# A change to a kernel

A Trainium2 kernel in raw Bass for eight cores. Each change is traced through the code before it is run; then its result is given, and at the end why.

## The inputs

From the reference program:

~~~python
D_MODEL = 1024
BATCH = 8
SEQ = 2048
DEPTH = 2
DEC_BATCH = 128
DEC_SEQ = 1
A_WIDTH = D_MODEL * 3 // 8
A_DK = 64
A_DV = 64
A_HEADS = A_WIDTH // A_DK
B_WIDTH = D_MODEL * 3 // 8
B_DV = 64
B_HEADS = B_WIDTH // B_DV
B_DK = B_DV // 2
B_QK = B_HEADS * B_DK
GLA_RANK = 16
GLA_TAU = 16.0
C_WIDTH = D_MODEL - A_WIDTH - B_WIDTH
C_GROUP = 16
C_GROUPS = C_WIDTH // C_GROUP
C_STATE = 64
MIX_WIDTH = A_WIDTH + B_WIDTH + C_WIDTH
CHUNK = 64
NORM_EPS = 1e-6
IN_SIZES = (A_WIDTH, A_WIDTH, A_WIDTH, A_WIDTH, B_QK, B_QK, B_WIDTH, B_WIDTH, GLA_RANK, C_WIDTH, C_WIDTH)
IN_TOTAL = sum(IN_SIZES)
def setup_inputs(seed: int = 0) -> dict:
    key = jax.random.key(seed)
    ks = jax.random.split(key, 32)
    f32 = jnp.float32
    def nrm(k, shape, scale):
        return jax.random.normal(k, shape, f32) * scale
    log_dt = jax.random.uniform(ks[20], (DEPTH, C_GROUPS), f32,
                                minval=math.log(1e-3), maxval=math.log(1e-1))
    a_im = math.pi * jnp.arange(C_STATE, dtype=f32)
    return {
        'x_prompt': nrm(ks[0], (BATCH, SEQ, D_MODEL), 1.0),
        'x_sample': nrm(ks[1], (DEC_BATCH, DEC_SEQ, D_MODEL), 1.0),
        'state_hgrn': nrm(ks[2], (DEPTH, DEC_BATCH, A_HEADS, A_DK, A_DV), 0.5),
        'state_gla': nrm(ks[3], (DEPTH, DEC_BATCH, B_HEADS, B_DK, B_DV), 1.0),
        'state_s5_re': nrm(ks[4], (DEPTH, DEC_BATCH, C_GROUPS, C_STATE), 0.5),
        'state_s5_im': nrm(ks[5], (DEPTH, DEC_BATCH, C_GROUPS, C_STATE), 0.5),
        'norm_g': 1.0 + nrm(ks[6], (DEPTH, D_MODEL), 0.02),
        'w_in': nrm(ks[7], (DEPTH, D_MODEL, IN_TOTAL), D_MODEL ** -0.5),
        'hg_lb_logits': nrm(ks[8], (DEPTH, A_WIDTH), 0.5),
        'hg_norm_g': 1.0 + nrm(ks[9], (DEPTH, A_WIDTH), 0.02),
        'gla_w2': nrm(ks[10], (DEPTH, GLA_RANK, B_QK), GLA_RANK ** -0.5),
        'gla_b2': nrm(ks[11], (DEPTH, B_QK), 0.01),
        'gla_norm_g': 1.0 + nrm(ks[12], (DEPTH, B_WIDTH), 0.02),
        's5_A_re': -0.5 + nrm(ks[13], (DEPTH, C_GROUPS, C_STATE), 0.01),
        's5_A_im': a_im + nrm(ks[14], (DEPTH, C_GROUPS, C_STATE), 0.01),
        's5_B_re': nrm(ks[15], (DEPTH, C_GROUPS, C_STATE, C_GROUP), (2 * C_GROUP) ** -0.5),
        's5_B_im': nrm(ks[16], (DEPTH, C_GROUPS, C_STATE, C_GROUP), (2 * C_GROUP) ** -0.5),
        's5_C_re': nrm(ks[17], (DEPTH, C_GROUPS, C_GROUP, C_STATE), C_STATE ** -0.5),
        's5_C_im': nrm(ks[18], (DEPTH, C_GROUPS, C_GROUP, C_STATE), C_STATE ** -0.5),
        's5_D': nrm(ks[19], (DEPTH, C_WIDTH), 1.0),
        's5_log_dt': log_dt,
        's5_w_glu': nrm(ks[21], (DEPTH, C_WIDTH, C_WIDTH), C_WIDTH ** -0.5),
        's5_b_glu': nrm(ks[22], (DEPTH, C_WIDTH), 0.01),
        'w_out': nrm(ks[23], (DEPTH, MIX_WIDTH, D_MODEL), MIX_WIDTH ** -0.5),
        'final_norm_g': 1.0 + nrm(ks[24], (D_MODEL,), 0.02),
    }
~~~

## The kernel

This version passes the check below. Parts that the changes do not touch are left out, as marked.

~~~python
import math
import numpy as np
import ml_dtypes
from contextlib import ExitStack
import concourse.bass as bass
import concourse.mybir as mybir
from concourse.bass_utils import run_bass_kernel_spmd
F32 = mybir.dt.float32
BF16 = mybir.dt.bfloat16
I32 = mybir.dt.int32
AF = mybir.ActivationFunctionType
ALU = mybir.AluOpType
AX = mybir.AxisListType
NCORES = 8
D = 1024
INT = 3216
EPS = 1e-6
NT = 16
NP = NT // 2
NL = 2
# ... lines 21 to 24 left out
C_FA, C_QA, C_ZC, C_UC, C_IA, C_VB, C_ZA, C_ZB = 400, 784, 1168, 1424, 1680, 2064, 2448, 2832
COLS = np.concatenate([np.arange(a, b) for a, b in (
# ... lines 27 to 33 stand in the diff
               ("gain", 6), ("b2", 2), ("bglu", 2), ("Dc", 2), ("D4", 8), ("lbh0", 64), ("lbh1", 64), ("b2bh", 32)):
    PAR[_n] = (_o, _w)
# ... lines 36 to 54 left out
def bl(ap, n):
    sh = list(ap.shape)
    return ap.unsqueeze(len(sh)).broadcast_to(sh + [n])
def bm(ap, n):
    sh = list(ap.shape)
    return ap.unsqueeze(1).broadcast_to([sh[0], n] + sh[1:])
# ... lines 61 to 64 left out
def pair_at(p):
    for l in range(NL):
        if NP * l <= p - BUBBLE * l < NP * (l + 1):
            return p - BUBBLE * l
    return None
# ... lines 70 to 94 left out
def build():
    nc = bass.Bass("TRN2", target_bir_lowering=False, dynamic_dma_scratch_size=8192)
    es = ExitStack()
    with es:
        NTOK = NT * 128
        NTOT = NT * NL
# ... lines 101 to 108 left out
        xsm = din("xsm", [16, D])
# ... lines 110 to 132 left out
        y0s = dint("y0s", [16, D])
        def f32(name, shape):
            return es.enter_context(nc.sbuf_tensor(name, shape, F32))
# ... lines 136 to 141 left out
        nrow, krow, hsel, gsel = cf[:, 0:65], cf[:, 65:74], cf[:, 74:76], cf[0:96, 76:79]
# ... lines 143 to 157 left out
        lgp, GE1 = f32("lgp", [96, 512]), f32("GE1", [96, 512])
# ... lines 159 to 165 stand in the diff
        m1 = f32("m1", [128, 768])
        mixb = b16("mixb", [128, 768])
        mixT = b16("mixT", [128, NMT, 6, 128])
        U, Z = f32("U", [128, 5, 64]), f32("Z", [128, 5, 64])
        SHp, SGp = b16("SHp", [128, 3, 2, 64]), b16("SGp", [96, 2, 3, 64])
        c0, c1, nc1, lnc = (f32(n, [128, 3]) for n in ("c0", "c1", "nc1", "lnc"))
# ... lines 172 to 177 left out
        X = b16("X", [128, 2, 8, 64])
        V = f32("V", [128, 2, 8, 65])
        cw = f32("cw", [128, 2, 8])
        TT = f32("TT", [128, 2112])
# ... lines 182 to 195 left out
        sx_in, sxb, sx = TT[0:16, 0:1024], TT[0:16, 1024:1536].bitcast(BF16), TT[0:16, 1024:2048]
# ... lines 197 to 213 left out
        R, O, M, S = psum("pR", 1024), psum("pO", 1024), psum("pM"), psum("pS")
# ... lines 215 to 238 left out
        TAIL = (NP, NP)
        def tensor_program(pe):
            own = Own(s["pe_own"])
            freed = {k: (s["Wc"], 0) for k in ("A0", "A1", "M", "S", "R0", "R1", "O")}
            def weights_ready(P, n):
                if P % NP == 0:
                    pe.wait_ge(s["wsc"], 30 * (P // NP) + n)
# ... lines 246 to 307 left out
            def blk_T(T, n):
                P, c, a = T // 2, T % 2, BANK["T"][n]
                weights_ready(P, 24)
                pe.wait_ge(*freed["A%d" % a])
                for k in range(8):
                    i = pe.matmul(A[a][:, :], lhsT=hT[P % 2][:, k, c * 128:(c + 1) * 128], rhs=win[:, k, C_IA + 512 * n:C_IA + 512 * n + 512],
                                  start=(k == 0), stop=(k == 7))
                i.then_inc(s["T%d" % n], 1)
                freed["A%d" % a] = s["T%de" % n], T + 1
            def lg(P):
                pe.wait_ge(s["GLe"], 2 * P + 2)
                pe.wait_ge(s["w2l"], 16 * (P // NP + 1))
                pe.wait_ge(*freed["M"])
                for b in range(2):
                    i = pe.matmul(M[0:96, b * 256:(b + 1) * 256], lhsT=w2s[96:112, b * 96:(b + 1) * 96], rhs=rbT[96:112, :],
                                  tile_position=(96, 0))
                i.then_inc(s["lg"], 1)
                freed["M"] = s["lgx"], P + 1
# ... lines 326 to 336 left out
            def att_G(T):
                P, t = T // 2, slice(T % 2 * 128, T % 2 * 128 + 128)
                pe.wait_ge(s["Gk"], P + 1)
                pe.wait_ge(*freed["R0"])
                pe.wait_ge(*freed["R1"])
                for r, b in ((1, 0), (0, 0), (1, 1), (0, 1), (2, 0), (2, 1)):
                    if (r, b) == (2, 0):
                        i.then_inc(*own.up())
                        pe.wait_ge(*own.now())
                    o = (b * 512 + 256) if r == 2 else r * 512 + b * 128
                    p_ = slice(32 * r, 32 * r + 32)
                    i = pe.matmul(R[:, o:o + 128], lhsT=Gk[p_, b, t], rhs=Gq[p_, b, t], tile_position=(32 * r, 0))
                i.then_inc(s["Gat"], 1)
                freed["R0"] = freed["R1"] = s["Gm"], T + 1
# ... lines 351 to 403 left out
            def mix_transposes(T):
                pe.wait_ge(s["mix"], T + 1)
                pe.wait_ge(*freed["M"])
                for k in range(6):
                    i = pe.transpose(bf(M)[:, k * 128:(k + 1) * 128], mixb[:, k * 128:(k + 1) * 128], ident)
                i.then_inc(s["mxT"], 1)
                freed["M"] = s["mxe"], T + 1
# ... lines 411 to 420 left out
            def s5_out(Q, kc):
                pe.wait_ge(s["X"], Q + 1)
# ... lines 423 to 444 left out
            def out_proj(T, n):
                a = "A%d" % BANK["o"][n] if T % 2 else "R%d" % n
                if n == 0:
                    weights_ready(T // 2, 30)
                    pe.wait_ge(s["mxe"], T + 1)
                    pe.wait_ge(s["oc"], T // 4 + 1)
                pe.wait_ge(*freed[a])
                for k in range(8):
                    w = mixT[:, T % NMT, k, :] if k < 6 else oc[:, k - 6, (T % 4) * 128:(T % 4 + 1) * 128]
                    i = pe.matmul(OB(T, n), lhsT=w, rhs=wout[:, k, n * 512:(n + 1) * 512], start=(k == 0), stop=(k == 7))
                i.then_inc(s["o%d" % n], 1)
                freed[a] = s["r%d" % n], T + 1
# ... lines 457 to 522 left out
            def sample_out(l):
                pe.wait_ge(*dve_s.at("mix", l))
# ... lines 525 to 538 left out
            for i in range(-2, LAST + 1):
                Pm2, Pm1, P0, P1, P2 = (pair_at(i + d) for d in (-2, -1, 0, 1, 2))
                Qi = P0 // 2 if P0 is not None and P0 % 2 else None
                Qo = Pm1 // 2 if Pm1 is not None and Pm1 % 2 else None
                G = [i - pos(NP * l) for l in range(NL)]
# ... lines 544 to 546 left out
                if P0 is not None:
                    blk_T(2 * P0, 0)
# ... lines 549 to 567 stand in the diff
                    att_H(2 * P0 + 1)
                    k_transposes(2 * P0 + 1)
                if P2 is not None:
                    x_transposes(2 * P2)
                if P1 is not None:
                    blocks_FA(P1)
# ... lines 574 to 582 stand in the diff
                for l in range(NL):
                    if G[l] == 4:
                        sample_s5(l)
                if P1 is not None:
# ... lines 587 to 598 stand in the diff
                    elif G[l] == 4:
                        sample_y(l)
# ... lines 601 to 611 stand in the diff
                    if G[l] == 0:
                        tables_B(l)
                        tables_T(l)
                    elif G[l] == TAIL[l]:
                        sample_out(l)
        def scalar_program(a):
# ... lines 618 to 624 left out
            def tables_lb(l):
# ... lines 626 to 631 left out
                act(lnc[:, :], c1[:, :], AF.Ln).then_inc(*act_p.up("lnc"))
# ... lines 633 to 656 left out
            def square_x(T):
                a.wait_ge(s["ldx"], 16 * (T + 1))
                a.wait_ge(s["xT"], T)
                a.wait_ge(s["sqy"], max(0, T - T % 2 - NT - 8))
                act(xs[:, :], xin[:, :], AF.Square, accum_out=rs_x[:, 0:1]).then_inc(s["sqx"], 1)
            def move_hT(T):
# ... lines 663 to 665 left out
                act(hT[P % 2][:, :, c * 128:(c + 1) * 128], bf(A[BANK["x"]]).rearrange("p (k t) -> p k t", k=8), AF.Copy).then_inc(s["hT"], 1)
            def tanh_f(P, n):
                b = A[BANK["FA"][n]]
                a.wait_ge(s["FA"], 2 * P + n + 1)
                a.wait_ge(s["Hk"], P)
                act(thn[:, 512 * n:512 * n + (512, 256)[n]], b[:, 0:(512, 256)[n]], AF.Tanh, scale=-0.5).then_inc(s["thn"], 1)
            def move_G(P, n):
# ... lines 673 to 676 left out
                if n:
                    a.wait_ge(s["lg"], P)
                    i = act(rbT[96:112, :], b[96:112, 0:256], AF.Copy)
                i.then_inc(s["GLe"], 1)
            def move_k(T):
                a.wait_ge(s["kTr"], T + 1)
                a.wait_ge(s["st"], T)
                act(kt[:, :], bf(M)[:, 0:576], AF.Copy).then_inc(s["kt"], 1)
            def silu_q(P, n):
                b = A[BANK["QA"][n]]
                a.wait_ge(s["QA"], 2 * P + n + 1)
                a.wait_ge(s["Hq"], P)
                act(qs[:, 512 * n:512 * n + (512, 256)[n]], b[:, 0:(512, 256)[n]], AF.Silu).then_inc(s["qs"], 1)
            def move_ZU(P, n):
                Q, h = P // 2, P % 2
                a.wait_ge(s["ZU"], 2 * P + n + 1)
# ... lines 693 to 698 left out
            def move_T(T, n):
# ... lines 700 to 707 left out
                elif n == 1:
                    a.wait_ge(s["mix"], max(0, T - 1))
# ... lines 710 to 715 left out
            def square_o(T):
                a.wait_ge(s["oG"], T + 1)
                a.wait_ge(s["mix"], T)
                act(m1[:, :].rearrange("p (a b) -> p a b", a=2), o3(), AF.Square).then_inc(s["osq"], 1)
            def move_mix(T):
                a.wait_ge(s["mxT"], T + 1)
                a.wait_ge(s["o1"], max(0, T - NMT + 1))
                if T in (4, NT):
                    a.wait_ge(*dve_p.at("Gp", T // NT))
                    a.wait_ge(*pool_p.at("Cm", T // NT))
                act(mixT[:, T % NMT, :, :].rearrange("p k t -> p (k t)"), bf(M)[:, 0:768], AF.Copy).then_inc(s["mxe"], 1)
            def log_g(P):
                a.wait_ge(s["lg"], P + 1)
# ... lines 729 to 739 left out
                i.then_inc(s["lf"], 1)
# ... lines 741 to 747 stand in the diff
                    act(E1[:, j * 256:(j + 1) * 256], lf[:, j * 256:(j + 1) * 256], AF.Exp, bias=lnc[:, j:j + 1])
                act(dd[P % 2][:, 0, 0:3, :].rearrange("p j c -> p (j c)"), hs[:, :], AF.Exp)
                act(dd[P % 2][:, 1, 0:3, :].rearrange("p j c -> p (j c)"), lf[:, :].rearrange(ends, j=6)[:, :, 127], AF.Exp).then_inc(*own.up())
# ... lines 751 to 754 left out
                act(dd[P % 2][0:96, 0, 3:5, :].rearrange("p j c -> p (j c)"), gs[:, :], AF.Exp, scale=-1.0 / 16)
                act(dd[P % 2][0:96, 1, 3:5, :].rearrange("p j c -> p (j c)"), lgp[:, :].rearrange(ends, j=4)[:, :, 127], AF.Exp,
# ... lines 757 to 768 left out
            def square_y(T, nx):
                a.wait_ge(s["r1"], T + 1)
                a.wait_ge(s["r0"], T + 1)
                a.wait_ge(s["fin"], max(0, T - NT - 1))
                a.wait_ge(s["xT"], nx)
                a.wait_ge(s["sqy"], T - NT)
                act(xs[:, :], xr[T % 2][:, :], AF.Square, accum_out=rs_f[:, T % 2, 0:1]).then_inc(s["sqy"], 1)
            def sample_sq(l):
                a.wait_ge(s["ld_xs"], 16 * (2 * l + 1))
                act(sxb, sx_in, AF.Square, accum_out=ssm[0:16, 0:1]).then_inc(*act_s.up("sq"))
            def sample_hT(l):
                a.wait_ge(*pe_s.at("xT", l))
                act(hTs[:, :, :].rearrange("p k t -> p (k t)"), bf(A[0])[:, 0:128], AF.Copy).then_inc(*act_s.up("hT"))
            def sample_in(l):
                a.wait_ge(*pe_s.at("FA", l))
                act(TT[0:16, 0:384], A[1][0:16, 0:384], AF.Tanh, scale=-0.5).then_inc(*act_s.up("thn"))
                a.wait_ge(*pe_s.at("QA", l))
# ... lines 786 to 807 left out
            def sample_eG(l):
# ... lines 809 to 813 left out
                act(bhG[:, 0, 0:32], bhG[:, 0, 0:32], AF.Exp, scale=-1.0 / 16).then_inc(*act_s.up("eG"))
# ... lines 815 to 829 left out
            for i in range(-2, LAST + 1):
                Pm2, Pm1, P0, P1, P2 = (pair_at(i + d) for d in (-2, -1, 0, 1, 2))
                Qo = Pm1 // 2 if Pm1 is not None and Pm1 % 2 else None
                G = [i - pos(NP * l) for l in range(NL)]
# ... lines 834 to 841 left out
                if i == NP:
                    tables_lb(1)
                    silu_set()
# ... lines 845 to 855 stand in the diff
                    tables_lb(0)
# ... lines 857 to 859 left out
                        sample_sq(l)
# ... lines 861 to 866 stand in the diff
                if P2 is not None:
                    move_hT(2 * P2)
                if P1 is not None:
                    tanh_f(P1, 0)
                    tanh_f(P1, 1)
# ... lines 872 to 877 left out
                    tanh_glu(Qo, 1)
# ... lines 879 to 900 stand in the diff
                    tables_sin(0)
                lnexp_set()
# ... lines 903 to 918 stand in the diff
                        silu_set()
# ... lines 920 to 922 left out
                    elif G[l] == TAIL[l]:
# ... lines 924 to 926 left out
        def vector_program(v):
            own = Own(s["dve_own"])
            def serial(i):
                i.then_inc(*own.up())
                v.wait_ge(*own.now())
            def mul(out, x, y):
                return v.tensor_tensor(out=out, in0=x, in1=y, op=ALU.mult)
            def add(out, x, y):
                return v.tensor_tensor(out=out, in0=x, in1=y, op=ALU.add)
            def sub(out, x, y):
                return v.tensor_tensor(out=out, in0=x, in1=y, op=ALU.subtract)
# ... lines 938 to 1032 left out
            def tables_G(l, k0):
# ... lines 1034 to 1054 left out
                if k0:
                    v.memset(V[:, :, :, 0], 0.0).then_inc(*dve_p.up("Gp"))
            def tables_D(l):
                v.wait_ge(*act_p.at("Tm3", l))
                D4 = pv(l, "D4")
                for g in range(4):
                    p_, c_ = slice(32 * g, 32 * g + 32), slice(32 * (3 - g), 32 * (3 - g) + 32)
                    mul(ygf[p_, 0:256].rearrange("p (q e) -> p q e", q=8), bl(D4[p_, :], 32), bm(ident[p_, p_], 8)).then_inc(s["D4"], 1)
# ... lines 1063 to 1076 left out
            def scans(P):
# ... lines 1078 to 1082 left out
                v.tensor_tensor_scan(out=lf[:, :], data0=hmask, data1=lf[:, :], initial=0.0, op0=ALU.mult, op1=ALU.add).then_inc(s["Hb"], 1)
                v.wait_ge(s["lgp"], P + 1)
                serial(v.tensor_reduce(out=gs[:, :], in_=g3[:, :, 0:64], axis=AX.X, op=ALU.add))
                serial(sub(g3[:, :, 0], g3[:, :, 0], gs[:, :]))
                v.tensor_tensor_scan(out=lgp[:, :], data0=hmask[0:96, 0:512], data1=lgp[:, :], initial=0.0, op0=ALU.mult, op1=ALU.add).then_inc(s["Gb"], 1)
            def qk_tilde(P):
# ... lines 1089 to 1093 left out
                stt(Hk[:, :, :].rearrange(fl), thn[:, :], 1.0, lf[:, :], ALU.add, ALU.mult).then_inc(s["Hk"], 1)
                v.wait_ge(s["GE"], P + 1)
                v.wait_ge(s["oG"], 2 * P)
# ... lines 1097 to 1128 stand in the diff
                v.wait_ge(s["oH"], T)
                for p_, t_ in ((slice(0, 128), slice(64, 128)), (slice(0, 64), slice(0, 64))):
                    n = p_.stop
                    i = mul(attH[p_, :, :, t_], R4[p_, :, :, t_], tri[p_, t_].unsqueeze(1).unsqueeze(2).broadcast_to([n, 2, 3, 64]))
                i.then_inc(s["Hm"], 1)
            def mask_G(T):
# ... lines 1135 to 1137 left out
                for p_, t_ in ((slice(0, 128), slice(64, 128)), (slice(0, 64), slice(0, 64))):
                    n = p_.stop
                    i = mul(attG[p_, :, :, t_], R4[p_, :, :, t_], tri[p_, t_].unsqueeze(1).unsqueeze(2).broadcast_to([n, 2, 3, 64]))
                i.then_inc(s["Gm"], 1)
            def reduce_o(T):
                v.wait_ge(s["osq"], T + 1)
                v.wait_ge(s["rs"], T)
                v.tensor_reduce(out=rs_h[:, 0, :], in_=m1[:, :].rearrange("p (h v) -> p h v", h=12), axis=AX.X,
                                op=ALU.add).then_inc(s["ms"], 1)
            def mix(T):
                v.wait_ge(s["rs"], T + 1)
                v.wait_ge(s["mxT"], T)
                o4 = O[:, :].rearrange("p (a b) -> p a b", a=2)[:, :, 0:384].rearrange("p a (h v) -> p a h v", h=6)
                r3 = rs_h[:, 1, :].rearrange("p (a h) -> p a h", a=2)
                mul(m1[:, :].rearrange("p (a h v) -> p a h v", a=2, h=6), o4, bl(r3, 64)).then_inc(s["mx1"], 1)
                v.wait_ge(s["mx1"], T + 1)
                v.wait_ge(s["T2e"], T + 1)
                if T % NT == 0:
                    v.wait_ge(*pool_p.at("Cm", T // NT))
                mul(mixb[:, :], m1[:, :], sg[:, T % 2, :]).then_inc(s["mix"], 1)
            def s5_e(Q, ri):
                l, n = Q // 4, Q % 4
                v.wait_ge(s["Wc"], 2 * Q + ri + 1)
                if ri == 0:
                    if n == 0 and l:
                        v.wait_ge(s["ss_y"], 16)
# ... lines 1164 to 1170 left out
            def s5_scan(Q):
# ... lines 1172 to 1174 left out
                sub(V[:, 0, :, 1:65], w[0], w[3])
                serial(add(V[:, 1, :, 1:65], w[1], w[2]))
                for ri in range(2):
                    z = V[:, ri, :, :].rearrange("p q n -> p (q n)")
                    i = v.tensor_tensor_scan(out=z, data0=zmask, data1=z, initial=0.0, op0=ALU.mult, op1=ALU.add)
                serial(i)
                for ri in range(2):
                    i = mul(TP[ri].rearrange("p (e n) -> p e n", e=2), bm(V[:, ri, :, :].rearrange("p q n -> p (q n)"), 2),
                            F2[:, :, :, :].rearrange("p e q n -> p e (q n)"))
                serial(i)
                v.wait_ge(s["yq"], 2 * Q)
                v.wait_ge(s["oc"], Q)
                sub(X[:, 0, :, :], x[0][:, :, 0:64], x[3][:, :, 0:64])
                add(X[:, 1, :, :], x[1][:, :, 0:64], x[2][:, :, 0:64]).then_inc(s["X"], 1)
                sub(V[:, 0, :, 0], x[0][:, :, 64], x[3][:, :, 64])
                serial(add(V[:, 1, :, 0], x[1][:, :, 64], x[2][:, :, 64]))
                if Q % 4 == 3:
                    if Q > 4:
                        v.wait_ge(s["st_xf"], 16)
                    v.tensor_copy(out=cw[:, :, :], in_=V[:, :, :, 0]).then_inc(s["cw"], 1)
            def s5_gate(Q, kc):
                v.wait_ge(s["th"], 2 * Q + kc + 1)
                serial(stt(th, th, 1.0, yg[:, kc, :], ALU.add, ALU.mult))
# ... lines 1198 to 1200 left out
            def residual(T):
                v.wait_ge(s["ldr%d" % (T % 2)], 16 * (T // 2 + 1))
                for n in range(2):
                    v.wait_ge(s["o%d" % n], T + 1)
                    x_ = xr[T % 2][:, n * 512:(n + 1) * 512]
                    add(x_, x_, OB(T, n)).then_inc(s["r%d" % n], 1)
            def final(T):
                v.wait_ge(s["rsy"], T - NT + 1)
                serial(scale(rs_f[:, T % 2, 2:3], rs_f[:, T % 2, 1:2], D ** 0.5))
                stt(xr[T % 2][:, :], xr[T % 2][:, :], rs_f[:, T % 2, 2:3], gfr[:, :], ALU.mult, ALU.mult).then_inc(s["fin"], 1)
            def sample_xs(l):
                v.wait_ge(*pool_s.at("rstd", l))
                scale2(sxb, sx_in, ssm[0:16, 2:3], D ** 0.5).then_inc(*dve_s.up("xs"))
            def sample_keys(l):
                v.wait_ge(s["ldb"], 16 * 7 * (l + 1))
                serial(mul(bhH[:, 0, :], bhH[:, 0, :], c1h[:, :]))
                add(bhH[:, 3, :], bhH[:, 0, :], c1h[:, :]).then_inc(*dve_s.up("hk"))
                v.wait_ge(*dve_s.at("hk", l))
                serial(sub(bhH[:, 0, :], c0h[:, :], bhH[:, 0, :]))
                add(bhG[:, 0, 0:32], bhG[:, 0, 0:32], b2h[:, :]).then_inc(*dve_s.up("gz"))
                scale(bhG[:, 1, 0:32], bhG[:, 1, 0:32], 32 ** -0.5).then_inc(*dve_s.up("gq"))
            def sample_read(l, k):
# ... lines 1223 to 1225 left out
                v.tensor_reduce(out=o_, in_=KV[k % 2].rearrange("p (k v) -> p v k", k=8), axis=AX.X, op=ALU.add).then_inc(*dve_s.up("R%d" % k))
# ... lines 1227 to 1229 left out
                if part == (7, 3)[m]:
                    serial(mul(ob[:, 2, :], ob[:, m, :], ob[:, m, :]))
                    v.tensor_reduce(out=ssm[0:96, 3 + m:4 + m], in_=ob[:, 2, :], axis=AX.X, op=ALU.add).then_inc(*dve_s.up("ms%d" % m))
# ... lines 1233 to 1235 left out
            def sample_s5(l):
# ... lines 1237 to 1248 left out
                add(x1[:, 1], xt[:, 0], Bu[:, 1]).then_inc(*dve_s.up("x1"))
# ... lines 1250 to 1260 left out
            def sample_mix(l):
                v.wait_ge(s["ldo"], 32 * (l + 1))
                mul(sgs[:, :], so_, sgs[:, :]).then_inc(*dve_s.up("mix"))
            def sample_res(l):
                v.wait_ge(s["ld_xs"], 32 * (l + 1))
                for n in range(2):
                    v.wait_ge(*pe_s.at("o%d" % n, l))
                    x_ = sx[:, n * 512:(n + 1) * 512]
                    add(x_, x_, A[n][0:16, :]).then_inc(*dve_s.up("r%d" % n))
# ... lines 1270 to 1281 left out
            for i in range(-2, LAST + 1):
                Pm2, Pm1, P0, P1 = (pair_at(i + d) for d in (-2, -1, 0, 1))
                Qi = P0 // 2 if P0 is not None and P0 % 2 else None
                Qo = Pm1 // 2 if Pm1 is not None and Pm1 % 2 else None
                G = [i - pos(NP * l) for l in range(NL)]
# ... lines 1287 to 1293 left out
                    tables_B(0)
# ... lines 1295 to 1300 stand in the diff
                if P0 is not None:
# ... lines 1302 to 1307 stand in the diff
                    elif G[l] == 5:
                        sample_read(l, 5)
                    elif G[l] == 7:
# ... lines 1311 to 1369 left out
                if P1 is not None:
                    scans(P1)
# ... lines 1372 to 1374 left out
                if Pm2 is not None:
                    residual(2 * Pm2 + 1)
                if i == NP:
                    tables_B(1)
                for l in range(NL):
                    if G[l] == 4:
                        sample_read(l, 4)
                    elif G[l] == 6:
# ... lines 1383 to 1392 stand in the diff
                        sample_keys(l)
                    elif g == 7:
# ... lines 1395 to 1397 left out
                    elif g == TAIL[l]:
# ... lines 1399 to 1404 left out
                if i == NP - 1:
                    scale_win(1, 0)
# ... lines 1407 to 1412 stand in the diff
                i.then_inc(*own.up())
                p.wait_ge(*own.now())
            def power(out, x, n):
                r, c = x.shape
                serial(p.tensor_scalar(out=x, in0=x, scalar1=n * EPS, scalar2=None, op0=ALU.add))
                return p.tensor_tensor(out=out, in0=x, in1=mhalf[0:r, 0:c], op=ALU.pow)
            def weights_in(l, c):
                p.wait_ge(s[("FA", "ZU", "T2")[c]], NT * l)
# ... lines 1421 to 1425 left out
            def weights_out(l):
                p.wait_ge(s["o1"], NT * l)
# ... lines 1428 to 1431 left out
            def weights_gate(l):
                p.wait_ge(s["lg"], NP * l)
# ... lines 1434 to 1441 left out
            def tables_C(l):
# ... lines 1443 to 1448 stand in the diff
                Cr, Ci = (pv(l, n).rearrange("p (q c) -> p q c", q=8) for n in ("Cr", "Ci"))
                a_, b_ = (t.rearrange(k16, k=3, q=8) for t in PT)
                sh = [128, 3, 8, 16]
                for k0 in (0, 3, 6):
                    for ri, (Pa, Xa, Pb, Xb) in enumerate(((Pr3, Cr, ni3, Ci), (nr3, Ci, ni3, Cr))):
                        p.tensor_tensor(out=a_, in0=Pa[:, k0:k0 + 3, :].unsqueeze(3).broadcast_to(sh), in1=Xa.unsqueeze(1).broadcast_to(sh),
                                        op=ALU.mult)
                        serial(p.tensor_tensor(out=b_, in0=Pb[:, k0:k0 + 3, :].unsqueeze(3).broadcast_to(sh),
                                               in1=Xb.unsqueeze(1).broadcast_to(sh), op=ALU.mult))
                        for h in range(2):
                            p_ = slice(64 * h, 64 * h + 64)
                            i = p.tensor_tensor(out=Cm[p_, ri, :, k0:k0 + 3, 16 * h:16 * h + 16].rearrange("p q k c -> p k q c"), in0=a_[p_], in1=b_[p_], op=ALU.add)
# ... lines 1461 to 1464 left out
            def sample_state(l, k):
# ... lines 1466 to 1473 left out
                if k == 8:
                    p.wait_ge(*act_s.at("eG", l))
                if k > 1:
                    p.wait_ge(*dve_s.at("R%d" % (k - 2), l))
                if k % 6 == 0:
                    p.wait_ge(s["X"], 4 * l + 2 + k // 6)
# ... lines 1480 to 1482 left out
                p.tensor_tensor(out=S0, in0=S0, in1=KV[k % 2], op=ALU.add).then_inc(*pool_s.up("S%d" % k))
                p.wait_ge(*pool_s.at("S%d" % k, l))
                p.tensor_tensor(out=K3, in0=S03, in1=bl(b[:, q_, ks], 64), op=ALU.mult).then_inc(*pool_s.up("P%d" % k))
# ... lines 1486 to 1494 left out
            def rstd_y(T):
                p.wait_ge(s["sqy"], T - NT + 1)
                power(rs_f[:, T % 2, 1:2], rs_f[:, T % 2, 0:1], D).then_inc(s["rsy"], 1)
# ... lines 1498 to 1505 left out
            for i in range(-2, LAST + 1):
                Pm2, P0, P2 = (pair_at(i + d) for d in (-2, 0, 2))
# ... lines 1508 to 1535 left out
                if P2 is not None:
                    scale_x(2 * P2 + 1)
# ... lines 1538 to 1546 left out
                    if G[l] == -1:
                        tables_C(l)
# ... lines 1549 to 1558 stand in the diff
                        for m in range(2):
                            p.wait_ge(*dve_s.at("ms%d" % m, l))
                            power(ssm[0:96, 5 + m:6 + m], ssm[0:96, 3 + m:4 + m], 64).then_inc(*pool_s.up("rs%d" % m))
                    elif G[l] == TAIL[l] and l == NL - 1:
# ... lines 1563 to 1565 left out
        def sync_program(sp):
# ... lines 1567 to 1570 left out
            def x_load(T):
                l = T // NT
                sp.wait_ge(s["xs"], T)
                if l:
                    sp.wait_ge(s["sty%d" % (T % 2)], 16 * ((T - NT) // 2 + 1))
                sp.dma_start(out=xin[:, :], in_=(y0 if l else xp)[(T % NT) * 128:(T % NT + 1) * 128, :]).then_inc(s["ldx"], 16)
            def r_load(T):
                l = T // NT
                sp.wait_ge(s["sty%d" % (T % 2)], 16 * (T // 2))
                sp.dma_start(out=xr[T % 2][:, :], in_=(y0 if l else xp)[(T % NT) * 128:(T % NT + 1) * 128, :]).then_inc(
                    s["ldr%d" % (T % 2)], 16)
            def y_store(T):
                if T >= NT:
                    sp.wait_ge(s["fin"], T - NT + 1)
                    dst = yp
                else:
                    sp.wait_ge(s["r1"], T + 1)
                    sp.wait_ge(s["r0"], T + 1)
                    dst = y0
                sp.dma_start(out=dst[(T % NT) * 128:(T % NT + 1) * 128, :], in_=xr[T % 2][:, :]).then_inc(s["sty%d" % (T % 2)], 16)
# ... lines 1591 to 1620 left out
            def state_load(l, k):
                m, part = SST[k]
                sp.wait_ge(s["X"], 4 * l + (2 if k < 6 else 3))
# ... lines 1624 to 1643 left out
            for i in range(-2, LAST + 1):
                Pm2, Pm1, P0, P1, P2 = (pair_at(i + d) for d in (-2, -1, 0, 1, 2))
                G = [i - pos(NP * l) for l in range(NL)]
                if P2 is not None:
                    x_load(2 * P2)
                if i == NP - 1:
# ... lines 1650 to 1665 stand in the diff
                        sp.dma_start(out=sx, in_=(y0s if l else xsm)[:, :]).then_inc(s["ld_xs"], 16)
                for l in range(NL):
                    if G[l] in (4, 6):
                        state_store(l, 3 * G[l] - 12)
# ... lines 1670 to 1675 stand in the diff
                            state_store(l, k)
# ... lines 1677 to 1687 stand in the diff
                            state_store(l, k)
# ... lines 1689 to 1691 left out
                    elif G[l] in (3, 5):
                        for k in range(3):
                            state_load(l, k + 3 * (G[l] - 3))
                    elif G[l] == 7:
                        head_out(l, 0)
                        head_out(l, 1)
                    elif G[l] == TAIL[l]:
                        if l == 0:
                            sp.wait_ge(*dve_s.at("r1", l))
                            sp.dma_start(out=y0s[:, :], in_=sx).then_inc(s["ss_y"], 16)
                        else:
                            sp.wait_ge(s["yo"], 1)
                            sp.dma_start(out=ysm[:, :], in_=sx).then_inc(s["ss_y"], 16)
                if P0 is not None and P0 % NP == NP - 1:
                    l = P0 // NP
                    sp.wait_ge(s["Sfin"], l + 1)
                    sp.dma_start(out=hgp[l].rearrange("(j a) k v -> (a k) j v", a=2), in_=Z[:, 0:3, :]).then_inc(s["st_S"], 16)
# ... lines 1709 to 1714 stand in the diff
                sp.wait_ge(s["stq%d" % j], 16 * 4 * NL)
# ... lines 1716 to 1718 left out
            sp.wait_ge(s["ss_y"], 32)
# ... lines 1720 to 1794 left out
~~~

## The check

Each version is built for the chip and then run in the instruction-level simulator with its race detector on. The run must end, and the outputs must be finite and agree with the reference within bounds. A version can fail by a data race, a semaphore race, a deadlock, NaN or inf, wrong values, a read of memory that it has not written, or a refusal by the build. The simulator fills memory that was never written with NaN and refuses most reads of bytes that still belong to an earlier tile.

## Change 1, to the kernel above

~~~diff
--- before.py
+++ after.py
@@ -27,7 +27,7 @@
     (1536, 1632), (1728, 1824), (1632, 1728), (2688, 2704), (1824, 1920), (384, 768), (0, 384), (2960, 3216),
     (2704, 2960), (768, 1152), (1920, 2304), (1152, 1536), (2304, 2688))])
 CHUNKS = ((0, 784), (784, 1680), (1680, 3216))
-BANK = {"T": (0, 1, 0), "G": (1, 0), "FA": (0, 1), "QA": (1, 0), "ZU": (1, 0), "o": (1, 0), "x": 1}
+BANK = {"T": (0, 1, 0), "G": (1, 0), "FA": (0, 1), "QA": (1, 0), "ZU": (1, 0), "o": (0, 1), "x": 1}
 PAR = {}
 _o = 0
 for _n, _w in (("Are", 8), ("Aim", 8), ("ldt", 8), ("Br", 128), ("Bi", 128), ("Cr", 128), ("Ci", 128), ("lb0", 3), ("lb1", 3),
@@ -159,7 +159,7 @@
         Gq, Gk = b16("Gq", [96, 2, 256]), b16("Gk", [96, 2, 256])
         hs, gs = f32("hs", [128, 6]), f32("gs", [96, 4])
         dd = [f32("dd%d" % i, [128, 2, 5, 2]) for i in range(2)]
-        de, eH, eG = f32("de", [128, 2, 5]), f32("eH", [128, 2, 3, 2]), f32("eG", [96, 2, 2, 3])
+        eH, eG = f32("eH", [128, 2, 3, 2]), f32("eG", [96, 2, 2, 3])
         kt = b16("kt", [128, 576])
         attH, attG = b16("attH", [128, 2, 3, 128]), b16("attG", [128, 2, 3, 128])
         vv, sg = b16("vv", [128, 2, 768]), b16("sg", [128, 2, 768])
@@ -549,19 +549,18 @@
                     blk_T(2 * P0, 1)
                 if Qi is not None:
                     s5_in(Qi, 0)
-                if Pm1 is not None:
-                    mix_transposes(2 * Pm1 + 1)
                 if P0 is not None:
-                    blk_T(2 * P0, 2)
                     att_H(2 * P0)
                     k_transposes(2 * P0)
-                if P0 is not None:
+                    blk_T(2 * P0, 2)
                     att_G(2 * P0)
                     state(2 * P0)
                 if Qi is not None:
                     s5_in(Qi, 1)
                 if P1 is not None:
                     blocks_G(P1)
+                if Pm1 is not None:
+                    mix_transposes(2 * Pm1 + 1)
                 if P0 is not None:
                     out_H(2 * P0)
                     out_G(2 * P0)
@@ -574,9 +573,9 @@
                 if Qo is not None:
                     s5_glu(Qo, 0)
                 if P0 is not None:
+                    att_G(2 * P0 + 1)
                     for n in range(3):
                         blk_T(2 * P0 + 1, n)
-                    att_G(2 * P0 + 1)
                     state(2 * P0 + 1)
                 if Qo is not None:
                     s5_glu(Qo, 1)
@@ -587,12 +586,11 @@
                     blocks_QA(P1)
                 if P1 is not None:
                     blocks_ZU(P1)
+                if P1 is not None:
+                    lg(P1)
                 if P0 is not None:
-                    mix_transposes(2 * P0)
                     out_H(2 * P0 + 1)
                     out_G(2 * P0 + 1)
-                if P1 is not None:
-                    lg(P1)
                 for l in range(NL):
                     if G[l] == 2:
                         sample_x(l)
@@ -601,11 +599,15 @@
                     elif G[l] == 6:
                         sample_glu(l)
                 if Pm2 is not None:
-                    for c in range(2):
-                        for n in range(2):
-                            out_proj(2 * Pm2 + c, n)
+                    for n in range(2):
+                        out_proj(2 * Pm2, n)
+                if P0 is not None:
+                    mix_transposes(2 * P0)
                 if P2 is not None:
                     x_transposes(2 * P2 + 1)
+                if Pm2 is not None:
+                    for n in range(2):
+                        out_proj(2 * Pm2 + 1, n)
                 for l in range(NL):
                     if G[l] == 2:
                         sample_in(l)
@@ -741,7 +743,7 @@
             def exps(P):
                 ends = "p (j t) -> p j t"
                 a.wait_ge(s["Hb"], P + 1)
-                a.wait_ge(s["de"], P)
+                a.wait_ge(s["SG"], max(0, 2 * P - 2))
                 if P % NP == 0:
                     a.wait_ge(*act_p.at("lnc", P // NP))
                 for j in range(3):
@@ -845,11 +847,9 @@
                 if P0 is not None:
                     move_T(2 * P0, 0)
                     move_T(2 * P0, 1)
-                if Pm1 is not None:
-                    move_mix(2 * Pm1 + 1)
                 if P0 is not None:
+                    move_k(2 * P0)
                     move_T(2 * P0, 2)
-                    move_k(2 * P0)
                 if P2 is not None:
                     square_x(2 * P2)
                 if i == -2:
@@ -861,6 +861,8 @@
                 if P1 is not None:
                     move_G(P1, 0)
                     move_G(P1, 1)
+                if Pm1 is not None:
+                    move_mix(2 * Pm1 + 1)
                 if P0 is not None:
                     square_o(2 * P0)
                     move_k(2 * P0 + 1)
@@ -879,22 +881,16 @@
                 if i == NP:
                     tables_sin(1)
                     silu_set()
+                if P2 is not None:
+                    square_x(2 * P2 + 1)
                 if P1 is not None:
                     silu_q(P1, 0)
                     silu_q(P1, 1)
                 if P1 is not None:
                     move_ZU(P1, 0)
                     move_ZU(P1, 1)
-                if P0 is not None:
-                    move_mix(2 * P0)
-                if P0 is not None:
-                    square_o(2 * P0 + 1)
-                if P2 is not None:
-                    square_x(2 * P2 + 1)
-                for l in range(NL):
-                    if G[l] == 2:
-                        sample_hT(l)
-                    elif G[l] == 6:
+                for l in range(NL):
+                    if G[l] == 6:
                         sample_tanh(l)
                 if i == -2:
                     move_hT(2 * P2 + 1)
@@ -903,16 +899,23 @@
                 if P1 is not None:
                     log_f(P1)
                     log_g(P1)
+                if P0 is not None:
+                    move_mix(2 * P0)
+                    square_o(2 * P0 + 1)
+                for l in range(NL):
+                    if G[l] == 2:
+                        sample_hT(l)
                 if P2 is not None and i > -2:
                     move_hT(2 * P2 + 1)
+                nx = NTOT if P2 is None else 2 * P2 + 2
+                if Pm2 is not None and Pm2 >= NP:
+                    square_y(2 * Pm2, nx)
                 if P1 is not None:
                     exps(P1)
                 for l in range(NL):
                     if G[l] == 4:
                         sample_eG(l)
                 if Pm2 is not None and Pm2 >= NP:
-                    nx = NTOT if P2 is None else 2 * P2 + 2
-                    square_y(2 * Pm2, nx)
                     square_y(2 * Pm2 + 1, nx)
                 for l in range(NL):
                     if G[l] == 2:
@@ -1097,32 +1100,33 @@
                 mul(Gq[:, :, :], qk[:, :, 0, :], GE1[:, :].rearrange("p (b t) -> p b t", b=2)).then_inc(s["Gq"], 1)
                 mul(Gk[:, :, :], qk[:, :, 1, :], lgp[:, :].rearrange("p (b t) -> p b t", b=2)).then_inc(s["Gk"], 1)
             def state_decay(P):
-                d, d_ = dd[P % 2], dd[1 - P % 2]
+                d = dd[P % 2]
                 v.wait_ge(s["GE"], P + 1)
-                mul(de[:, 0, :], d_[:, 1, :, 1], d[:, 0, :, 0])
-                mul(de[:, 1, :], d[:, 1, :, 0], d[:, 0, :, 1]).then_inc(s["de"], 1)
-                v.wait_ge(s["de"], P + 1)
-                mul(eH[:, :, :, :], bl(de[:, :, 0:3], 2), hsel.unsqueeze(1).unsqueeze(1).broadcast_to([128, 2, 3, 2]))
-                serial(mul(eG[:, :, :, :], bl(de[0:96, :, 3:5], 3), gsel.unsqueeze(1).unsqueeze(1).broadcast_to([96, 2, 2, 3])))
+                for c in range(2):
+                    mul(eH[:, c, :, :], bl(d[:, 0, 0:3, c], 2), bm(hsel, 3))
+                    i = mul(eG[:, c, :, :], bl(d[0:96, 0, 3:5, c], 3), bm(gsel, 2))
+                serial(i)
             def state_in(T):
-                c = T % 2
+                d, c = dd[T // 2 % 2], T % 2
                 if T % NT == 0:
                     serial(v.memset(U[:, :, :], 0.0))
                     if T:
                         v.wait_ge(s["st_S"], 32)
-                v.wait_ge(s["U"], T)
+                v.wait_ge(s["SG"], T)
                 v.wait_ge(s["oH"], T)
                 mul(SHp[:, :, :, :], U[:, 0:3, :].unsqueeze(2).broadcast_to([128, 3, 2, 64]), bl(eH[:, c, :, :], 64)).then_inc(s["SHp"], 1)
                 v.wait_ge(s["oG"], T)
                 mul(SGp[:, :, :, :], U[0:96, 3:5, :].unsqueeze(2).broadcast_to([96, 2, 3, 64]), bl(eG[:, c, :, :], 64)).then_inc(s["SGp"], 1)
-                serial(mul(Z[:, :, :], U[:, :, :], bl(de[:, c, :], 64)))
+                serial(mul(Z[:, :, :], U[:, :, :], bl(d[:, 0, :, c], 64)))
             def state_out(T):
                 v.wait_ge(s["st"], T + 1)
                 add(U[:, :, :], Z[:, :, :], M[:, 0:320].rearrange("p (j v) -> p j v", j=5)).then_inc(s["U"], 1)
+                v.wait_ge(s["U"], T + 1)
+                mul(U[:, :, :], U[:, :, :], bl(dd[T // 2 % 2][:, 1, :, T % 2], 64)).then_inc(s["SG"], 1)
             def state_final(T):
-                v.wait_ge(s["U"], T + 1)
-                serial(mul(Z[:, :, :], U[:, :, :], bl(dd[T // 2 % 2][:, 1, :, 1], 64)))
-                mul(Z[:, 0:3, :], Z[:, 0:3, :], bl(c1[:, :], 64)).then_inc(s["Sfin"], 1)
+                v.wait_ge(s["SG"], T + 1)
+                mul(Z[:, 0:3, :], U[:, 0:3, :], bl(c1[:, :], 64))
+                v.tensor_copy(out=Z[0:96, 3:5, :], in_=U[0:96, 3:5, :]).then_inc(s["Sfin"], 1)
             def mask_H(T):
                 R4 = R[:, :].rearrange("p (a h t) -> p a h t", a=2, h=4)[:, :, 0:3, :]
                 v.wait_ge(s["Hat"], T + 1)
@@ -1295,6 +1299,8 @@
                 if i == -1:
                     scale_win(0, 2)
                     tables_G(0, 0)
+                if Pm1 is not None and P0 is None:
+                    mix(2 * Pm1 + 1)
                 if i == NP:
                     tables_lb(1)
                     tables_EF(1)
@@ -1302,6 +1308,11 @@
                     qk_tilde(P0)
                     state_decay(P0)
                     state_in(2 * P0)
+                if Pm1 is not None and P0 is not None:
+                    mix(2 * Pm1 + 1)
+                Pm3 = pair_at(i - 3)
+                if Pm3 is not None and Pm3 >= NP:
+                    final(2 * Pm3 + 1)
                 for l in range(NL):
                     if G[l] == 1:
                         tables_D(l)
@@ -1383,10 +1394,8 @@
                         sample_read(l, 10)
                 if P0 is not None:
                     reduce_o(2 * P0 + 1)
-                    mix(2 * P0 + 1)
                 if Pm2 is not None and Pm2 >= NP:
                     final(2 * Pm2)
-                    final(2 * Pm2 + 1)
                 for l in range(NL):
                     g = G[l]
                     if g == 3:
@@ -1407,6 +1416,7 @@
                     scale_win(1, 1)
                 if i == NP + 2:
                     scale_wout(1)
+            final(NTOT - 1)
         def gpsimd_program(p):
             own = Own(s["pool_own"])
             def serial(i):
@@ -1443,6 +1453,7 @@
                 k8, k16 = "p (k q) -> p k q", "p (k q c) -> p k q c"
                 p.wait_ge(*dve_p.at("pow", l))
                 p.wait_ge(s["yq"], 8 * l)
+                p.wait_ge(s["mxT"], NT * l)
                 sm = SM[l]
                 Pr3, Pi3 = sm[:, 96:168].rearrange(k8, k=9), sm[:, 168:240].rearrange(k8, k=9)
                 nr3, ni3 = sm[:, 240:312].rearrange(k8, k=9), sm[:, 312:384].rearrange(k8, k=9)
@@ -1549,10 +1560,11 @@
                 if i == NP:
                     p.wait_ge(s["ss_y"], 16)
                     p.memset(Gp[:, :, :, :, :].rearrange("p r q k e -> p (r q k e)"), 0.0).then_inc(s["Gz"], 1)
+                if Pm2 is not None and Pm2 >= NP:
+                    rstd_y(2 * Pm2)
                 if P0 is not None:
                     rstd_o(2 * P0 + 1)
                 if Pm2 is not None and Pm2 >= NP:
-                    rstd_y(2 * Pm2)
                     rstd_y(2 * Pm2 + 1)
                 for l in range(NL):
                     if G[l] == 7:
@@ -1650,16 +1662,13 @@
                     params(1)
                 if Pm1 is not None and Pm1 % 2:
                     y_back(Pm1 // 2)
+                Pm3 = pair_at(i - 3)
+                if Pm3 is not None:
+                    y_store(2 * Pm3)
                 if Pm2 is not None:
                     r_load(2 * Pm2)
-                    r_load(2 * Pm2 + 1)
-                for l in range(NL):
-                    if G[l] == 2:
-                        sp.wait_ge(s["X"], 4 * l + 1)
-                        if l:
-                            sp.wait_ge(s["ss_y"], 16)
-                        sp.dma_start(out=sx_in, in_=(y0s if l else xsm)[:, :]).then_inc(s["ld_xs"], 16)
-                    elif G[l] == TAIL[l]:
+                for l in range(NL):
+                    if G[l] == TAIL[l]:
                         sp.wait_ge(s["X"], 4 * l + 4)
                         head_in(l, 0)
                         head_in(l, 1)
@@ -1670,6 +1679,10 @@
                         state_load(l, 3 * G[l] - 9)
                 if P2 is not None:
                     x_load(2 * P2 + 1)
+                if Pm3 is not None:
+                    y_store(2 * Pm3 + 1)
+                if Pm2 is not None:
+                    r_load(2 * Pm2 + 1)
                 for l in range(NL):
                     if G[l] in (4, 6):
                         for k in range(3 * G[l] - 11, 3 * G[l] - 9):
@@ -1677,11 +1690,13 @@
                             state_load(l, k + 3)
                 if P1 is not None and P1 % 2:
                     u_out(P1 // 2)
-                if Pm2 is not None:
-                    y_store(2 * Pm2)
-                    y_store(2 * Pm2 + 1)
-                for l in range(NL):
-                    if G[l] == 2:
+                for l in range(NL):
+                    if G[l] == 1:
+                        sp.wait_ge(s["X"], 4 * l + 1)
+                        if l:
+                            sp.wait_ge(s["ss_y"], 16)
+                        sp.dma_start(out=sx_in, in_=(y0s if l else xsm)[:, :]).then_inc(s["ld_xs"], 16)
+                    elif G[l] == 2:
                         sample_out(l)
                     elif G[l] in (4, 6):
                         for k in range(3 * G[l] - 9, 3 * G[l] - 6):
@@ -1709,6 +1724,8 @@
                     sp.dma_start(out=glp[l].rearrange("(b a) k v -> (a k) b v", a=3), in_=Z[0:96, 3:5, :]).then_inc(s["st_S"], 16)
                     sp.wait_ge(s["cw"], l + 1)
                     sp.dma_start(out=xfp[l, :, :], in_=cw[:, :, :].rearrange("p r q -> p (r q)")).then_inc(s["st_xf"], 16)
+            y_store(NTOT - 2)
+            y_store(NTOT - 1)
             for j in range(2):
                 sp.wait_ge(s["sty%d" % j], 16 * NTOT // 2)
             for j in range(3):
~~~

### Trace

**Step 1. Hunks in order.**
- BANK["o"] goes from (1, 0) to (0, 1), so for odd T out_proj n=0 uses A0 and n=1 uses A1.
- Buffer `de` is dropped.
- Tensor: mix_transposes(2*Pm1+1) moves after blocks_G; blk_T(.,2) moves after k_transposes; att_G(odd) moves before blk_T(odd); lg moves before out_H(odd); mix_transposes(2*P0) moves between out_proj(even) and x_transposes; out_proj(odd) comes last.
- Scalar: exps waits on SG instead of de; move_mix, move_k, square_x, square_o, sample_hT and square_y move.
- Vector: state_decay, state_in, state_out and state_final are rewritten; mix(odd) moves to the next trip; final(odd) moves to trip i-3; a last final is added.
- Pool: tables_C gains a wait on mxT; rstd_y(2*Pm2) moves earlier.
- Sync: y_store moves to Pm3, r_load is split, and the sx_in load moves from G==2 to the late part of G==1.

**Step 2. The new state arithmetic.** The old Z was U times de, with de[0] = d_prev[1,1]·d[0,0]. Now U is scaled by dd[:,1,:,c] in state_out, and state_in multiplies by d[:,0,:,c]. The product is the same. `dd` has shape [128,2,5,2]; `d[:, 0, 0:3, c]` is [128,3], and bl gives [128,3,2]; `bm(hsel,3)` is [128,3,2]. eG[:, c] is [96,2,3]; `bl(d[0:96,0,3:5,c],3)` is [96,2,3] and `bm(gsel,2)` is [96,2,3]. The shapes close.

Are partitions 96..127 of dd[:, :, 3:5] written? The exps write `dd[P % 2][0:96, ...3:5]` only. The old `mul(de[:, 0, :], d_[:, 1, :, 1], ...)` also read all 128 partitions and five columns, so the read set is not new. Old P=0 also read dd[1] before any exps had filled it; an initialisation must be in omitted lines. The new code reads d[:,0] and d[:,1], both index values that the old code read for both buffers. No new bytes are read.

**Step 3. state_decay ordering.** The GE wait for P+1 precedes the reads, as before. Does eH get overwritten while state_in(2P-1) reads it? That is an earlier Vector instruction, followed by `serial(mul(Z...))` after the two reads. A serial increment from the last of an in-order engine's instructions covers the earlier ones if Vector completes in order; the skill calls ScalarE/VectorE queues strict FIFO. The final `serial(i)` waits on the last eG multiply, covering eH. This closes on FIFO.

**Step 4. SG and U.** state_out(T): the add increments U to T+1, the wait follows, and the multiply increments SG. Is `s["SG"]` a declared semaphore? The lines that define `s` are omitted. SGp is an increment name already; "SG" is not seen in any unchanged printed line. The old lines used "de", and the diff never adds a name where a printed list exists. If the dictionary were built from an explicit list, the diff would have had to touch it; a list without "SG" would fail with KeyError. The deciding lines are left out, and this is no finding.

state_in waits `s["SG"]` at T, closing the U read after write. At T=16, memset U follows the serial state_final chain: does the preceding state_final(15) read of U finish? It ends in tensor_copy → Sfin, and the memset follows on the same queue; `serial(memset)` starts after it. The memset writes U while the Z copy may still read it: Vector write after read on one queue. The old state_final also read U, but through a serial multiply. Now `mul(Z[:, 0:3], U[:, 0:3])` and the copy read U without an own wait. Between state_final(15) and state_in(16) lie residual, scans(P1) and qk_tilde(8), with serial calls: `serial(v.tensor_reduce(...gs...))` waits on a later instruction, which on a FIFO engine covers the copy. That closes it if scans(8) or qk_tilde runs between; qk_tilde(P0) prints immediately before state_decay, whose `serial(i)` precedes state_in(16). Closed.

**Step 5. exps overwriting dd.** exps(P) writes dd[P%2], last read for P-2 by state_out(2P-3) (T//2 = P-2). Its SG becomes 2P-2. The wait is `max(0, 2*P - 2)`. Exact. state_final(2P-3) reads only U and c1 now, not dd. The eH reads of d precede that SG on Vector. Closed.

**Step 6. state_final rows.** Z[:,3:5] formerly was written on 128 partitions; now rows 0:96, and the DMA reads Z[0:96, 3:5]. Z[:,0:3] = U·c1 and U is already decayed. Z is read by state_out's add earlier, complete by the U wait. Sync's Z read is covered by the Sfin wait if the multiply precedes in FIFO. The next Z write at T=16 is behind `st_S` at 32. Closed.

**Step 7. PSUM M and the freed chain.** M's users in the new tensor order for trip i:
- k_transposes(2P0), state(2P0), mix_transposes(2Pm1+1), k_transposes(2P0+1), state(2P0+1), lg(P1), mix_transposes(2P0).
- Each waits `freed["M"]`, set by the last user at generation, so the order is generic.

For Scalar: move_k(2P0), then move_mix(2Pm1+1) after move_G, then square_o(2P0), move_k(2P0+1), then log_g, then move_mix(2P0). This matches M's order. The pure waits need deadlock tracing.

**Step 8. mix order on Vector.** mix(2P+1) now runs in the next trip after state_in(2P0). It needs rs ≥ T+1 (Pool rstd_o(2P0+1) in the previous trip) and `mxT` ≥ T. mxT counts transposes: mix_transposes(2P) in trip P gives mxT 2P+1, so mix(2P+1) waiting for 2P+1 is met by the previous trip's Tensor end. mix_transposes(2Pm1+1) waits mix = 2Pm1+2; Vector reaches it after state_in(2P0), which needs SG, oH ≥ 2P0 (old out_H) and GE. No dependence on this trip's Tensor work. Tensor before that position has att_H, k_transposes, state(2P0), blocks_G. Is state_out(2P0) after mix on Vector? state itself has no wait on `mix`. Fine.

mix(odd) reads O[T], so out_H(2P0) must wait until mix(2P0-1) has read it: tensor out_H follows mix_transposes(2Pm1+1), which waits on mix. Closed also for Tensor by its position.

It also reads sg[:, T%2] with T odd: overwritten by move_T(T+2), later than `a.wait_ge(s["mix"], max(0, T - 1))` for n==1. For T' = 2P0+1 this waits mix ≥ 2P0, exactly mix(2P0-1). The n==2 piece follows.

m1: square_o(2P0) waits mix ≥ 2P0. Vector provides that at the trip's start. Closed.

**Step 9. move_T(even) on Scalar.** move_T(2P0,1) waits mix ≥ 2P0-1, i.e. mix(2P0-2) from the previous trip. Then move_k(2P0) before move_T(.,2). Tensor has k_transposes(2P0) before blk_T(.,2); blk_T(.,2) uses A0, freed by T0e. att_H(2P0) waits on R, and k_transposes waits M, freed by mxe of the previous trip's mix_transposes(2Pm1), moved by move_mix(2Pm1) in the previous trip. Closed.

**Step 10. out_proj against x_transposes.** Tensor: out_proj(2Pm2) in R, then mix_transposes(2P0), x_transposes(2P2+1) in A1, then out_proj odd A0, A1. R's freed for out_proj(even) needs Gm(2P0+1) from Vector. Next trip's blk_T(2P0,0) on A0 needs r0 of the odd out_proj, residual(2Pm2+1), on Vector late in the trip, before mix(odd) of the next trip. No cycle.

mix_transposes(2P0) waits mix(2P0) on Vector, whose position among omitted lines is unseen. If residual(2Pm2) precedes it, out_proj(2Pm2) precedes it on Tensor, so either order works. x_transposes(2P2+1) needs scale_x, dependent on Scalar square_x(2P2+1), which waits xT ≥ 2P2+1, met earlier in the trip. move_hT(2P2+1) follows move_mix(2P0) and square_o(2P0+1); square_o needs oG(2P0+2), before out_proj on Tensor, and mix ≥ 2P0+1. Good.

**Step 11. xr, y_store and r_load.** y_store(2Pm3), then r_load(2Pm2): r_load waits sty at 16·(T//2), which is the Pm3 store count. For T ≥ NT the store needs fin ≥ T-NT+1. final(2Pm3) ran on Vector in trip i-1. final(2Pm3+1) runs early in trip i, after mix. y_store(2Pm3+1) is before r_load(2Pm2+1). Vector early needs rsy from Pool rstd_y(odd) in trip i-1, which needs sqy. Closed.

Does pair_at(i-3) cover all T? 15 pairs fit within the loop, and `final(NTOT - 1)`, `y_store(NTOT - 2)` and `y_store(NTOT - 1)` follow for the last pair, provided LAST is the trip of Pm2 = 15. LAST is not printed. square_y(2Pm2) waits fin at T-NT-1, which is final(T-2), run in the previous trip. Closed.

**Step 12. tables_C and the new mxT wait.** For l=1 it waits mxT ≥ 16, from mix_transposes(15), one trip after pair 7. Could Pool block there before rstd_o(15)? Only with no bubble. tables_C also waits on `pow`, whose layer-1 tables the Vector starts at i == NP, and `P0 is None` with Pm1 present exists as a branch. So the wait falls in trip 8 or later, while rstd_o(15) belongs to trip 7. In trip 8 Vector runs mix(15) before tables_lb(1), and Tensor has only `s5_out` and blocks_G before the transposes. Closed.

**Step 13. O under out_H(odd).** mix_transposes(2P0) used to sit before it and carried the mix wait. Does anything else order mix(2P0)'s read of O? The `freed` dictionary has an "O" entry, so a release exists for that bank; out_H's own lines are left out. The separate count `mx1` is raised exactly at the O read. No fault is shown.

**Step 14. sx_in into TT.** The load moves to late G==1, with X ≥ 4l+1. s5_scan(4l) runs in that same trip and raises X before `sub(V[:, 0, :, 0], x[0][:, :, 64], ...)`. Do x's views lie in TT[0:16, 0:1024]? Their definitions are left out. Four products of 520 floats are 2080, which would fit TT's 2112, so the suspicion is real: the DMA would then write what Vector still reads. Preceding waits on Sync are xs ≥ 2P2+1 through Pool; whether that carries a later Vector tick is in unprinted Pool lines. It stays open, unproved. The l=1 wait on ss_y is kept and its store lies earlier on the queue.

**Step 15. Weighing.** The state rewrite, M order, xr cycle and tail all close on printed lines. The riskiest new access is the early sx_in load; its visible guard is `sp.wait_ge(s["X"], 4 * l + 1)`, which would fail as a race only if x shares those bytes and nothing else orders the tail. The forecast is a pass, with a data race as the main alternative.

Verdict before the run: it passes the check (chance of passing: 57 in 100).

### Result

The version failed with a data race.

~~~text
RaceCondition: Single-core race (core 0)
WRITE(TT) without proper synchronization with prior op READ(TT) which is DVE instruction #217, but this WRITE is only synchronized with DVE instructions through #216. The current op is SDMA packets on HWDGE queue of SP (qSPDynamicHW) engines 0,1,2,3,4,5,6,7,8,9,10,11,12,13,14,15 (#28 on engine 0).
Prior Instruction I-4031 : DVE TensorTensor out=[dt.float32@V_set:[[1040, 128], [65, 8]]] in=[dt.float32@TT_set+64:[[2112, 128], [65, 8]], dt.float32@TT_set+1624:[[2112, 128], [65, 8]]] op=AluOpType.subtract 
Current Instruction I-82 :  SP DMACopy out=[dt.float32@TT_set:[[2112, 16], [1, 1024]]] in=[dt.float32@xsm_set:[[1024, 16], [1, 1024]]] queue=qSPDynamicHW mode=Copy oob_is_err=True cce_op=AluOpType.bypass single_packet=False ant_dge_precooked=True  update:S[ld_xs]+=16
~~~

## Trying a fix

Step 14 found this: DVE #217 is the `V[:, 0, :, 0]` subtract reading TT columns 64 and 1624; `X` is raised at #216, and I-82 rewrites TT. The repair puts both carry reads before the `X` increment, covering every sync waiter, and makes Vector wait for it.

~~~diff
--- before.py
+++ after.py
@@ -1187,10 +1187,11 @@
                             F2[:, :, :, :].rearrange("p e q n -> p e (q n)"))
                 serial(i)
+                sub(V[:, 0, :, 0], x[0][:, :, 64], x[3][:, :, 64])
+                serial(add(V[:, 1, :, 0], x[1][:, :, 64], x[2][:, :, 64]))
                 v.wait_ge(s["yq"], 2 * Q)
                 v.wait_ge(s["oc"], Q)
                 sub(X[:, 0, :, :], x[0][:, :, 0:64], x[3][:, :, 0:64])
                 add(X[:, 1, :, :], x[1][:, :, 0:64], x[2][:, :, 0:64]).then_inc(s["X"], 1)
-                sub(V[:, 0, :, 0], x[0][:, :, 64], x[3][:, :, 64])
-                serial(add(V[:, 1, :, 0], x[1][:, :, 64], x[2][:, :, 64]))
+                v.wait_ge(s["X"], Q + 1)
                 if Q % 4 == 3:
                     if Q > 4:
~~~

All four TT-reading operations after the products now precede or carry the `X` increment, so the early `sx_in` load follows them. The preceding `serial(i)` protects the V carry writes, and the new `X` wait replaces the completion guarantee that the last serial gave. No count changes, and Vector waits only on its own earlier work. The main risk is another TT user in trip G==1 in left-out lines, or a separate hidden ordering fault. Chance of passing: 66 in 100.

The patched version passed the check.

The run confirms that the reordered carry reads close this race and that no other fault stops the check; the patched version was not run on a chip. The patch cures the fault and keeps the early load. It gives up the chance for `s5_out` to start before the carry operations, and after the products Vector now has one more wait for its own work than before. `state_load` and `sample_state` also wait on `s["X"]`; whether their buffers share bytes with the carry reads is not printed, so the run does not show that the new order matters to them.

## Why change 1 failed

The rule comes from the message and `s5_scan`: a wait on a count orders only what stands up to the instruction that raises it, so a wait on `s["X"]` says nothing of operations issued after it.

Before the change the load stood under `G[l] == 2`, behind the next trip's sync waits. The order likely came through one of them, such as `yg` in `y_back`; some of the lines that would show it are left out.

On a chip nothing orders the DMA against the Vector read, so corruption is possible; the DMA's latency would make it rare (not run).

The trace in hindsight. Step 14 found the place but left it "open, unproved", and step 15 forecast a pass. The printed code came near to closing it: the multiply writes `TP[ri].rearrange("p (e n) -> p e n", e=2)` with n = 8·65 = 520, so each half is 520 floats and both ri make 2080 of TT's 2112, while `sx_in` is TT[0:16, 0:1024]. The definitions of TP and x are unprinted, but the fit pointed to overlap, and the two read offsets, 64 and 1624 = 64 + 3·520, agree with it.

Step 14 did look for a carrier of the order, `xs` through Pool, and could not settle it on printed lines. An overlap that likely, with a printed guard that stops short of the reads, should have weighed as the finding.

Step 3 rests on `serial(i)` covering eH by order; step 13 closes on an unread "O" entry. Step 15 says that the xr cycle and the tail close on printed lines, but step 11 rests on `LAST`, which is not printed.

To carry over. When a write is moved closer to the semaphore that releases its buffer, find which instruction raises that semaphore and list every later read or write of the same bytes on that engine; each one that must come before the moved write needs some other order, or must move ahead of the increment.
